# A change to a kernel

A Trainium2 kernel in Tile. Each change is traced through the code before it is run; then its result is given, and at the end why.

## The inputs

From the reference program:

~~~python
D_MODEL = 1024
BATCH = 1
SEQ = 256
DEPTH = 2
N_MEM = 256
D_MIX = D_MODEL
CONV_HEADS = 4
CONV_DIM = D_MIX // 4
CONV_WIDTH = 3
REC_HEADS = 4
REC_DIM = D_MIX // 2
REC_HEAD_DIM = REC_DIM // REC_HEADS
REC_EXPAND = 128
REC_FDIM = REC_HEADS * REC_EXPAND
CHUNK = 64
POOL_DIM = D_MIX - CONV_DIM - REC_DIM
POOL_WINDOWS = (2, 4, 8, 16)
POOL_GROUP = POOL_DIM // len(POOL_WINDOWS)
D_IN = 3 * CONV_DIM + 2 * REC_FDIM + 2 * REC_DIM + POOL_DIM
CA_HEADS = 4
CA_HEAD_DIM = D_MODEL // CA_HEADS
D_FF = 2816
ALPHA = (2.0 * DEPTH) ** 0.25
BETA = (8.0 * DEPTH) ** -0.25
LN_EPS = 1e-5
RMS_EPS = 1e-6
kernel_name = 'hymba_style_conv_hgrn2_pool_hybrid'
_drawn_inputs = setup_inputs
def setup_inputs(seed: int = 0) -> dict:
    key = jax.random.key(seed)
    ks = jax.random.split(key, 24)
    f32 = jnp.float32
    nrm = lambda k, shp, sc: jax.random.normal(k, shp, f32) * sc
    return {
        'x': nrm(ks[0], (BATCH, SEQ, D_MODEL), 1.0),
        'mem': nrm(ks[1], (BATCH, N_MEM, D_MODEL), 1.0),
        'ffn1_gate': nrm(ks[2], (DEPTH, D_MODEL, D_FF), BETA * D_MODEL ** -0.5),
        'ffn1_up': nrm(ks[3], (DEPTH, D_MODEL, D_FF), BETA * D_MODEL ** -0.5),
        'ffn1_down': nrm(ks[4], (DEPTH, D_FF, D_MODEL), BETA * D_FF ** -0.5),
        'w_in': nrm(ks[5], (DEPTH, D_MODEL, D_IN), D_MODEL ** -0.5),
        'conv_w': nrm(ks[6], (DEPTH, CONV_WIDTH, CONV_DIM), CONV_WIDTH ** -0.5),
        'rec_lb': nrm(ks[7], (DEPTH, REC_FDIM), 0.5),
        'rec_norm_g': 1.0 + nrm(ks[8], (DEPTH, REC_DIM), 0.02),
        'pool_w': nrm(ks[9], (DEPTH, len(POOL_WINDOWS), POOL_GROUP, POOL_GROUP), POOL_GROUP ** -0.5),
        'pool_scale': 1.0 + nrm(ks[10], (DEPTH, POOL_DIM), 0.02),
        'w_out': nrm(ks[11], (DEPTH, D_MIX, D_MODEL), BETA * D_MIX ** -0.5),
        'ca_q': nrm(ks[12], (DEPTH, D_MODEL, D_MODEL), D_MODEL ** -0.5),
        'ca_k': nrm(ks[13], (DEPTH, D_MODEL, D_MODEL), D_MODEL ** -0.5),
        'ca_v': nrm(ks[14], (DEPTH, D_MODEL, D_MODEL), BETA * D_MODEL ** -0.5),
        'ca_o': nrm(ks[15], (DEPTH, D_MODEL, D_MODEL), BETA * D_MODEL ** -0.5),
        'ffn2_gate': nrm(ks[16], (DEPTH, D_MODEL, D_FF), BETA * D_MODEL ** -0.5),
        'ffn2_up': nrm(ks[17], (DEPTH, D_MODEL, D_FF), BETA * D_MODEL ** -0.5),
        'ffn2_down': nrm(ks[18], (DEPTH, D_FF, D_MODEL), BETA * D_FF ** -0.5),
        'ln_g': 1.0 + nrm(ks[19], (DEPTH, 4, D_MODEL), 0.02),
        'ln_b': nrm(ks[20], (DEPTH, 4, D_MODEL), 0.02),
    }
def setup_inputs(seed=0):
    import zlib
    import numpy as np
    out = dict(_drawn_inputs(seed))
    spreads = {}
    factors = {'rec_norm_g': 8.0, 'pool_scale': 8.0}
    for name, (base, spread) in spreads.items():
        noise = np.random.default_rng([zlib.crc32(name.encode()), seed]).standard_normal(out[name].shape)
        drawn = base * np.exp(spread * noise) if base else spread * noise
        out[name] = __import__('jax').numpy.asarray(drawn.astype(out[name].dtype))
    for name, factor in factors.items():
        out[name] = (out[name] * factor).astype(out[name].dtype)
    return out
~~~

## The kernel

This version passes the check below. Parts that the changes do not touch are left out, as marked.

~~~python
from contextlib import ExitStack, nullcontext
import concourse.bass as bass
import concourse.tile as tile
from concourse import mybir
from concourse._compat import with_exitstack
from concourse.masks import make_identity
F32 = mybir.dt.float32
F32R = mybir.dt.float32r
U8 = mybir.dt.uint8
AF = mybir.ActivationFunctionType
ALU = mybir.AluOpType
AX = mybir.AxisListType
E = mybir.EngineType
PSUM = bass.MemoryType.PSUM
P = 128
DEPTH = 2
SEQ = 256
DM = 1024
DFF = 2816
NT = SEQ // P
NK = DM // P
HEADS = 4
ALPHA = (2.0 * DEPTH) ** 0.25
LN_EPS = 1e-5
RMS_EPS = 1e-6
CHUNK = 512
LEVELS = (1, 2, 4, 8, 16, 32, 64)
WINDOWS = (2, 4, 8, 16)
PAD = 16
class Halves:
    def __init__(self):
        self.tiles = [None, None]
    def __getitem__(self, at):
        k = at[1]
        if isinstance(k, slice):
            n = k.start // 4
            return self.tiles[n][(at[0], slice(k.start - 4 * n, k.stop - 4 * n), *at[2:])]
        return self.tiles[k // 4][(at[0], k % 4, *at[2:])]
class Weights:
    def __init__(self, hi, lo, per, todo):
        self.hi, self.lo, self.per, self.todo = hi, lo, per, todo
    def at(self, k, cols):
        j, kk = divmod(k, self.per)
        return self.hi[j][:, kk, cols], self.lo[j][:, kk, cols]
@with_exitstack
def model(ctx: ExitStack, tc: tile.TileContext, t: dict, out: bass.AP):
    nc = tc.nc
    cst = ctx.enter_context(tc.tile_pool(name="cst", bufs=1))
    wp = ctx.enter_context(tc.tile_pool(name="wp", bufs=1))
    sm = ctx.enter_context(tc.tile_pool(name="sm", bufs=2))
    ps = ctx.enter_context(tc.tile_pool(name="ps", bufs=4, space=PSUM))
    def acc(shape=(P, 2, SEQ), tag="acc"):
        return ps.tile(list(shape), F32, tag=tag, name=tag)
    loads, normed, lows = [], [], []
    def split(hi, lo, src):
        nc.scalar.copy(hi, src)
        lows.append(nc.vector.tensor_tensor(lo, src, hi.bitcast(F32), op=ALU.subtract))
    def load(src, k0, nk, c0, ncol, fine=False, dealt=False, across=False):
        hi, lo, todo = [], [], []
        step = 2048 // ncol
        for a in range(k0, k0 + nk, step):
            half = step // 2
            raw = [
                wp.tile([P, 1024], F32, tag="raw", name="raw", bufs=6).rearrange("p (k c) -> p k c", c=ncol)
                for _ in range(2)
            ]
            part = 1 if fine else half
            for b in range(0, step, part):
                to = raw[b // half][:, b % half : b % half + part, :]
                if dealt:
                    c, u = divmod(a // 2, 2)
                    at = slice(c * CHUNK + 2 * P * b, c * CHUNK + 2 * P * (b + 1))
                    rows = src[at, c0 : c0 + ncol].rearrange("(p u) c -> p u c", u=2)[:, u, :]
                    loads.append(nc.sync.dma_start(to[:, 0, :], rows))
                elif across:
                    rows = src[:, c0 : c0 + ncol].rearrange("(p k) c -> p k c", p=P)
                    loads.append(nc.sync.dma_start(to, rows[:, a + b : a + b + part, :]))
                else:
                    loads.append(nc.sync.dma_start(
                        to, src[(a + b) * P : (a + b + part) * P, c0 : c0 + ncol].rearrange("(k p) c -> p k c", p=P)
                    ))
            for s in range(2):
                h = wp.tile([P, 1024], F32R, tag="whi", name="whi", bufs=8)
                w = wp.tile([P, 1024], F32R, tag="wlo", name="wlo", bufs=8)
                h = h.rearrange("p (k c) -> p k c", c=ncol)
                w = w.rearrange("p (k c) -> p k c", c=ncol)
                r = raw[s]
                if fine:
                    todo += [(h[:, b, :], w[:, b, :], r[:, b, :]) for b in range(half)]
                else:
                    split(h, w, r)
                hi.append(h)
                lo.append(w)
        return Weights(hi, lo, half, todo)
    def halves(a):
        return a.rearrange(
            "p (h c) -> p h c" if len(a.shape) == 2 else "p r (h c) -> p r h c", h=2
        )
    def product(o, w, x, start, stop, more=False):
        x = x.rearrange("p (h c) -> p c h" if len(x.shape) == 2 else "p r (h c) -> p r c h", h=2)
        o = o.rearrange("p (c h) -> p c h" if len(o.shape) == 2 else "p r (c h) -> p r c h", h=2)
        nc.tensor.matmul(o, w, x, start=start, stop=stop, skip_group_check=more)
    def sums(o):
        return o.rearrange("p (c h) -> p h c" if len(o.shape) == 2 else "p r (c h) -> p r h c", h=2)
    def mm_cols(w, cols, x):
        o = acc()
        for k in range(NK - 1):
            product(o, w.at(k, cols)[0], x[:, k], k == 0, False)
        for k in range(NK):
            product(o[:, 0, :], w.at(k, cols)[1], x[:, k, 0, :], False, False)
        product(o, w.at(NK - 1, cols)[0], x[:, NK - 1], False, True)
        return sums(o)
    def add(dst, o):
        dst = dst if len(dst.shape) == 3 else halves(dst)
        nc.scalar.copy(dst, o[:, 1])
        nc.vector.tensor_tensor(dst, o[:, 0], dst, op=ALU.add)
    def mm_rows(o, xh, xl, wh, wl, start, stop, more=False):
        product(o, xh, wh, start, False, more)
        product(o, xh, wl, False, False, more)
        product(o, xl, wh, False, stop, more)
    def tok(i):
        return slice(i * P, (i + 1) * P)
    prm = cst.tile([P, 32], F32, name="prm")
    invc = cst.tile([P, 2, PAD], F32, name="invc")
    lbs = cst.tile([P, DEPTH, HEADS], F32, name="lbs")
    oml = cst.tile([P, DEPTH, HEADS], F32, name="oml")
    nhalf = cst.tile([P, 16], F32, name="nhalf")[:, 0:HEADS]
    h = [cst.tile([P, DM], F32, name=f"h{i}") for i in range(NT)]
# ... lines 129 to 131 left out
    idn = cst.tile([P, P], F32, name="idn")
    make_identity(nc, idn)
    pdn = cst.tile([P, P], F32, name="pdn")
    nc.gpsimd.tensor_copy(pdn.rearrange("p (r b) -> p b r", b=4), idn.rearrange("p (b r) -> p b r", b=4))
    jdn = cst.tile([P, P], F32, name="jdn")
    nc.gpsimd.memset(jdn, 0.0)
    nc.gpsimd.affine_select(
        out=jdn, in_=jdn, compare_op=ALU.not_equal, fill=1.0, base=1 - P, pattern=[[1, P]], channel_multiplier=1
    )
    xT = cst.tile([P, NK, 2, SEQ], F32R, name="xT")
    mT = Halves()
    xTh, xTl = xT[:, :, 0, :], xT[:, :, 1, :]
    early_rows, early_memory = (cst.tile([P, 2048], F32, tag=f"mT{n}", name=f"early{n}") for n in range(2))
    kTh = cst.tile([P, NK, SEQ], F32R, name="kTh")
    kTl = cst.tile([P, NK, SEQ], F32R, name="kTl")
    def transposed_half(src, i, j, dh, dl, unit=idn, keep=None):
        pt = acc((P, 4, P))
        for k in range(4):
            nc.tensor.transpose(pt[:, k, :], src[:, (4 * j + k) * P : (4 * j + k + 1) * P], unit)
        split(dh[:, 4 * j : 4 * j + 4, tok(i)], dl[:, 4 * j : 4 * j + 4, tok(i)], pt)
        if keep:
            nc.scalar.copy(keep[j], pt)
    def transposed(src, i, dh, dl, unit=idn, keep=None):
        for j in range(2):
            transposed_half(src, i, j, dh, dl, unit, keep)
    def load_memory(mp, behind):
        m = early_memory.rearrange("p (b j k) -> p k b j", b=8, k=NK)
        with tc.issue_after(behind.ins):
            for a in range(4):
                nc.gpsimd.dma_start(
                    early_memory[a * 32 : a * 32 + 32].rearrange("p (b f) -> p b f", b=8),
                    t["mem"][0, :, a * 256 : (a + 1) * 256].rearrange("(b i) f -> i b f", i=32),
                )
        def later():
            for n in range(2):
                turned = mp.tile([P, NT, CHUNK], F32, tag="up", name="turned", bufs=1)
                for k in range(2):
                    nc.vector.transpose(
                        turned[:, k, :].rearrange("p (k b j) -> p k b j", k=2, j=32),
                        m[:, 4 * n + 2 * k : 4 * n + 2 * k + 2],
                    )
                mT.tiles[n] = cst.tile([P, 4, 2, SEQ], F32R, tag=f"mT{n}", name=f"mT{n}")
                for k in range(2):
                    d = slice(4 * n + 2 * k, 4 * n + 2 * k + 2)
                    split(mT[:, d, 0, :], mT[:, d, 1, :], turned[:, k, :].rearrange("p (k t) -> p k t", k=2))
        return later
    wpool = cst.tile([P, DEPTH, 2, P], F32, name="wpool")
    consts = cst.tile([P, 256], F32, name="consts")
    idc = consts[:, 0:32]
    masks = consts[:, 32:72].bitcast(U8).rearrange("p (b n c) -> p b n c", b=NT, c=16)
    nc.gpsimd.memset(nhalf, -0.5)
    cw = prm[:, 0:12].rearrange("p (l k j) -> p l k j", l=DEPTH, j=2)
    ng = prm[:, 20:28].rearrange("p (l h) -> p l h", l=DEPTH)
    psc = prm[:, 28:32].rearrange("p (l j) -> p l j", l=DEPTH)
    def small_parameters(op):
        spare = early_rows[:, 0:DM]
        rows = spare[:, 0:P]
        nc.gpsimd.memset(rows, 0.0)
        nc.gpsimd.dma_start(rows[0:12, :], t["conv_w"].rearrange("l k (j p) -> (l k j) p", p=P))
        nc.gpsimd.dma_start(rows[12:20, :], t["rec_lb"].rearrange("l (h p) -> (l h) p", p=P))
        nc.gpsimd.dma_start(rows[20:28, :], t["rec_norm_g"].rearrange("l (h p) -> (l h) p", p=P))
        nc.gpsimd.dma_start(rows[28:32, :], t["pool_scale"].rearrange("l (j p) -> (l j) p", p=P))
        nc.gpsimd.memset(wpool, 0.0)
        for g in range(2):
            q = slice(g * 64, g * 64 + 64)
            nc.gpsimd.dma_start(
                wpool[q, :, :, q].rearrange("r l j c -> r (l j) c"),
                t["pool_w"].rearrange("l (j g) r c -> g r (l j) c", g=2)[g],
            )
        narrow = [c for c in LEVELS if c < 32]
        mf = spare[:, P : P + NT * len(narrow) * 64].rearrange("p (b n c) -> p b n c", b=NT, c=64)
        nc.gpsimd.memset(mf, 1.0)
        for b in range(NT):
            for n, c in enumerate(narrow):
                m = mf[:, b, n, :].rearrange("p (a c) -> p a c", c=c)
# ... lines 207 to 218 left out
        cnt = op.tile([P, 2, PAD], F32, name="cnt", bufs=1)
        wcol = op.tile([P, 2], F32, name="wcol", bufs=1)
# ... lines 221 to 226 left out
        def later():
            pt = acc((P, P))
            nc.tensor.transpose(pt, rows, idn)
            nc.vector.tensor_copy(prm, pt[:, 0:32])
            for j in range(2):
                nc.vector.tensor_scalar_min(cnt[:, j, :], cnt[:, j, :], wcol[:, j : j + 1])
            nc.vector.reciprocal(invc, cnt)
            lb = [prm[:, 12:16], prm[:, 16:20]]
            mx = op.tile([P, HEADS], F32, name="mx", bufs=1)
            nc.vector.tensor_tensor(mx, lb[0], lb[1], op=ALU.max)
            e = op.tile([P, DEPTH, HEADS], F32, name="e", bufs=1)
            s = op.tile([P, HEADS], F32, name="s", bufs=1)
            for l in range(DEPTH):
                nc.vector.tensor_tensor(e[:, l, :], lb[l], mx, op=ALU.subtract)
            nc.scalar.activation(e, e, AF.Exp)
            nc.vector.tensor_tensor(s, e[:, 0, :], e[:, 1, :], op=ALU.add)
            nc.vector.reciprocal(s, s)
            for l in range(DEPTH):
                nc.vector.tensor_tensor(e[:, l, :], e[:, l, :], s, op=ALU.mult)
            nc.vector.tensor_tensor(lbs[:, 0, :], e[:, 0, :], e[:, 0, :], op=ALU.subtract)
            nc.vector.tensor_tensor(s, e[:, 0, :], e[:, 1, :], op=ALU.add)
            nc.vector.tensor_tensor(lbs[:, 1, :], s, e[:, 0, :], op=ALU.subtract)
            nc.vector.tensor_scalar(oml, lbs, -1.0, 1.0, op0=ALU.mult, op1=ALU.add)
        return later, made
    def ln_params(l, n):
        g = wp.tile([P, DM], F32, tag="lng", name="lng")
        b = wp.tile([P, DM], F32, tag="lnb", name="lnb")
        nc.sync.dma_start(g, t["ln_g"][l, n : n + 1, :].to_broadcast([P, DM]))
        nc.sync.dma_start(b, t["ln_b"][l, n : n + 1, :].to_broadcast([P, DM]))
        return g, b
    squares = kTh[:, 4:8, :].rearrange("p k c -> p (k c)")
    def finish(mm, y, scale, gb, units, last=False, junk=None):
        g, b = gb
        for i in range(NT):
            st = sm.tile([P, 4, 6], F32, tag="st", name="st")
            pieces, size = [slice(0, 512), slice(512, DM)], 512
            if last and i == NT - 1:
                pieces, size = [slice(0, 512), slice(512, 768), slice(768, DM)], 256
                c = slice(512, DM)
                v = halves(h[i][:, c])
                nc.vector.scalar_tensor_tensor(v, v, ALPHA / scale, sums(y[i][1]), op0=ALU.mult, op1=ALU.add)
            for c in pieces:
                n = c.start // 512
                v = halves(h[i][:, c])
                if len(pieces) == 3 and n:
                    o = acc((P, 256))
                    mm(i, n, slice(c.start - 512, c.stop - 512), o, None)
                    nc.vector.tensor_tensor(v, v, sums(o), op=ALU.add)
                else:
                    mm(
                        i, n, slice(0, 512), None,
                        None if last or not i or not n else lambda: transposed(h[0], 0, xTh, xTl, units[0]),
                    )
                    nc.vector.scalar_tensor_tensor(
                        v, v, ALPHA / scale, sums(y[i][n]), op0=ALU.mult, op1=ALU.add,
                        accum_out=None if junk is None else st[:, n, 0:1],
                    )
                for d in range(c.start, c.stop, size):
                    if junk is None:
                        nc.vector.bn_stats(st[:, d // size, :], h[i][:, d : d + size])
            mv = sm.tile([P, 2], F32, tag="mv", name="mv")
            rs = sm.tile([P, 1], F32, tag="rs", name="rs")
            if junk is not None:
                nc.vector.tensor_scalar(
                    mv[:, 0:1], st[:, 0, 0:1], st[:, 1, 0:1], -1.0 / DM, op0=ALU.add, op1=ALU.mult
                )
                nc.scalar.activation(junk, h[i], AF.Square, bias=mv[:, 0:1], accum_out=mv[:, 1:2])
                nc.vector.tensor_scalar(rs, mv[:, 1:2], 1.0 / DM, LN_EPS / scale / scale, op0=ALU.mult, op1=ALU.add)
            else:
                nc.vector.bn_aggr(mv, st[:, 0 : DM // size, :])
                nc.vector.tensor_scalar_add(rs, mv[:, 1:2], LN_EPS / scale / scale)
            nc.gpsimd.tensor_tensor(rs, rs, nhalf[:, 0:1], op=ALU.pow)
            cs = [slice(0, 512), slice(512, DM)]
            for c in cs:
                nc.vector.scalar_tensor_tensor(
                    h[i][:, c], h[i][:, c], mv[:, 0:1], g[:, c],
                    op0=ALU.subtract if junk is None else ALU.add, op1=ALU.mult,
                )
            for c in pieces:
                normed.append(nc.vector.scalar_tensor_tensor(
                    h[i][:, c], h[i][:, c], rs, b[:, c], op0=ALU.mult, op1=ALU.add
                ))
                if last:
# ... lines 310 to 312 left out
    def project_back(slabs, late, gb, scale, unit, between=lambda: None):
# ... lines 314 to 316 left out
        def mm(u, i, k, n):
            if u not in made:
                made[u] = slabs[u]()
            w, xh, xl = made[u]
            wh, wl = w.at(k, slice(n * 512, n * 512 + 512))
            mm_rows(
                y[i][n], xh[:, k, tok(i)], xl[:, k, tok(i)], wh, wl,
                u == 0 and k == 0, u == total - 1 and k == 1,
            )
        for u in range(total - late):
# ... lines 327 to 331 left out
        def tail(i, n, cols, alone, between):
            for u in range(total - late, total):
                if between is not None and u == total - late + 1:
                    between()
                for k in range(2):
                    mm(u, i, k, n)
        return finish(tail, y, scale, gb, (unit, unit), junk=squares if unit is pdn else None)
    def ffn(l, name, n, pend=None, last=False, early=None):
        gate, up, down = (t[f"{name}_{x}"][l] for x in ("gate", "up", "down"))
        with tc.tile_pool(name="ffn", bufs=2, reuse_waits="tile") as fp:
            acts = []
            def act_tiles():
                ah = fp.tile([P, 4, SEQ], F32R, tag="ah", name="ah", bufs=3)
                al = fp.tile([P, 4, SEQ], F32R, tag="al", name="al", bufs=3)
                return ah, al
            def products(o, w, i, k):
                wh, wl = w.at(k, slice(0, CHUNK))
                mm_rows(o, xTh[:, k, tok(i)], xTl[:, k, tok(i)], wh, wl, k == 0, k == NK - 1)
            def all_products(w):
                o = [acc((P, CHUNK)) for _ in range(NT)]
                for a in range(0, NK, 2):
                    for i in range(NT):
                        for k in range(a, a + 2):
                            products(o[i], w, i, k)
                return o
            def activations():
                return fp.tile([P, NT, CHUNK], F32, tag="sg", name="sg", bufs=1)
            def ordered(v):
                return v.rearrange("p (a k j) -> p a k j", a=4, j=32)
            def in_order(o):
                return o.rearrange("p (a j k) -> p a k j", a=4, j=32)
            def activate(s, i, og):
                nc.scalar.activation(ordered(s[:, i, :]), in_order(og), AF.Silu)
            def gated(s, i, ou):
                v = ordered(s[:, i, :])
                nc.vector.tensor_tensor(v, in_order(ou), v, op=ALU.mult)
            def turn(s):
                ah, al = act_tiles()
                x = fp.tile([P, 4, NT, P], F32, tag="dealt", name="dealt", bufs=1)
                for a in range(4):
                    nc.sync.dma_start(x[a * 32 : a * 32 + 32], s[:, :, a * P : (a + 1) * P])
                d = fp.tile([P, NT, 4, P], F32, tag="up", name="square", bufs=1)
                for i in range(NT):
                    nc.vector.transpose(
                        d[:, i].rearrange("p k (b r) -> p b k r", b=4),
                        x[:, :, i, :].rearrange("p b (k j) -> p b k j", k=4),
                    )
                d = d.rearrange("p i k t -> p k i t")
                split(*(y.rearrange("p k (i t) -> p k i t", i=NT) for y in (ah, al)), d)
                return ah, al
            def first():
                s = activations()
                wg = load(gate, 0, NK, 0, CHUNK, fine=pend is None)
                wu = load(up, 0, NK, 0, CHUNK) if pend is not None else None
                if pend is None:
                    idle = kTh[:, 0:2, :].rearrange("p k c -> p (k c)")
                    nc.vector.memset(idle.bitcast(F32), 0.0)
                    def busy(n):
                        for _ in range(n):
                            nc.tensor.matmul(blank, idle[:, 0:P], idle, start=True, stop=True)
                    with tc.manual_schedule(engines={E.Activation, E.DVE, E.PE}):
                        blank = acc((P, 512), "dn")
                        og = [acc((P, CHUNK), "dn") for _ in range(NT)]
                        def group(k, *tiles):
                            wh, wl = wg.at(k, slice(0, CHUNK))
                            for i in tiles:
                                xh, xl = xTh[:, k, tok(i)], xTl[:, k, tok(i)]
                                product(og[i], xh, wh, k == 0, False)
                                product(og[i], xl, wh, False, False)
                                product(og[i], xh, wl, False, k == NK - 1)
                        def turn_x(i, j):
                            pt = acc((P, 4, P))
                            for k in range(4):
                                nc.tensor.transpose(pt[:, k, :], h[i][:, (4 * j + k) * P : (4 * j + k + 1) * P], pdn)
                            whole.append((q[(2, 3, 0, 1)[2 * i + j]], pt))
                            return lambda: split(
                                *(x[:, 4 * j : 4 * j + 4, tok(i)] for x in (xTh, xTl)), pt
                            )
# ... lines 410 to 412 left out
                        busy(1)
                        parts.append(turn_x(0, 1))
                        busy(1)
                        parts.append(turn_x(1, 0))
                        parts.append(turn_x(1, 1))
                        parts[0]()
                        split(*wg.todo[0])
                        split(*wg.todo[1])
                        parts[2]()
                        split(*wg.todo[2])
                        parts[1]()
                        split(*wg.todo[3])
                        parts[3]()
                        group(0, 0)
# ... lines 427 to 429 left out
                        for k in range(2, NK):
                            if k + 2 < NK:
                                split(*wg.todo[k + 2])
                            if k < 6:
                                nc.scalar.copy(*whole[k - 2])
                            group(k, 0, 1)
                    wu = load(up, 0, NK, 0, CHUNK)
                    bx.extend(blocks_of_x())
                    ou = all_products(wu)
# ... lines 439 to 441 left out
                else:
                    for i in range(NT):
# ... lines 444 to 448 left out
                        for k in range(NK):
                            if i == 0 and k == NK // 2:
                                pend(q[0:2])
                            products(ou, wu, i, k)
                        gated(s, i, ou)
                return turn(s)
            def hidden(c0, between=lambda: None):
                s = activations()
                o = all_products(load(gate, 0, NK, c0, CHUNK))
                for i in range(NT):
                    activate(s, i, o[i])
                between()
                o = all_products(load(up, 0, NK, c0, CHUNK))
                for i in range(NT):
                    gated(s, i, o[i])
                return turn(s)
            def blocks_of_x():
                for n, i, j in ((2, 0, 0), (3, 0, 1)) if early is None else ():
                    part = (slice(None), slice(4 * j, 4 * j + 4), tok(i))
                    nc.vector.tensor_tensor(q[n], xTh[part].bitcast(F32), xTl[part].bitcast(F32), op=ALU.add)
                parts = [
                    tuple(y[:, 2 * n : 2 * n + 2, :].rearrange("p k (h t) -> p (k h) t", t=P) for y in (kTh, kTl))
                    for n in range(4)
                ]
                for n, o, a, b, op in (
                    (0, 1, 0, 1, ALU.subtract), (2, 0, 2, 0, ALU.subtract), (1, 2, 1, 2, ALU.subtract), (3, 3, 3, 2, ALU.add)
                ):
                    nc.vector.tensor_tensor(q[o], q[a], q[b], op=op)
                    split(*parts[n], q[o])
                return parts
            def by_seven(c0, bx, between):
                def rows_by_columns(r):
                    return r.rearrange("p (k c) -> p k c", c=CHUNK)
                def pieces(*tags):
                    return [
                        rows_by_columns(
                            (fp if "spare" in g else wp).tile([P, DM], F32, tag=g, name="raw", bufs=6 if g == "raw" else 1)
                        )
                        for g in tags
                    ]
                def block(m, j, to):
                    for i in range(2):
                        k = 4 * j + 2 * i
                        loads.append(nc.sync.dma_start(
                            to[i], m[k * P : (k + 2) * P, c0 : c0 + CHUNK].rearrange("(k p) c -> p k c", p=P)
                        ))
                    return to
                homes = [("spare0", "spare1"), ("lng", "lnb"), ("raw", "raw")]
                n = sevens.index(c0 // CHUNK)
                w00 = block(gate, 0, pieces(*homes[n % 3]))
                w01 = block(up, 0, pieces(*homes[(n + 1) % 3]))
                w10 = block(gate, 1, pieces("spare2", "raw"))
                def parts_of(r, plus=None):
                    hi, lo = [], []
                    for i in range(2):
                        if plus is not None:
                            nc.vector.tensor_tensor(r[i], r[i], plus[i], op=ALU.add)
                        h = wp.tile([P, 1024], F32R, tag="whi", name="whi", bufs=8)
                        w = wp.tile([P, 1024], F32R, tag="wlo", name="wlo", bufs=8)
                        h, w = (rows_by_columns(x) for x in (h, w))
                        split(h, w, r[i])
                        hi.append(h)
                        lo.append(w)
                    return Weights(hi, lo, 2, [])
                def part_of_x(i, j):
                    d = slice(4 * j, 4 * j + 4)
                    return xTh[:, d, tok(i)], xTl[:, d, tok(i)]
                def run(o, x, w, more=False):
                    for k in range(4):
                        wh, wl = w.at(k, slice(0, CHUNK))
                        mm_rows(o, x[0][:, k, :], x[1][:, k, :], wh, wl, k == 0 and not more, k == 3, more)
                def put(o, a, op, b):
                    nc.vector.tensor_tensor(ordered(o), in_order(a), ordered(b), op=op)
                s = activations()
                ef = fp.tile([P, NT, CHUNK], F32, tag="up", name="halves", bufs=1)
                e, f = ef[:, 0, :], ef[:, 1, :]
                def taken(o, bank):
                    nc.scalar.copy(ordered(o), in_order(bank))
                def more(to, m, j):
                    for i in range(2):
                        k = 4 * j + 2 * i
                        nc.gpsimd.dma_start(
                            to[i], m[k * P : (k + 2) * P, c0 : c0 + CHUNK].rearrange("(k p) c -> p k c", p=P),
                            accum_op=ALU.add,
                        )
                o = [acc((P, CHUNK)) for _ in range(3)]
                run(o[0], part_of_x(0, 0), parts_of(w00))
                taken(s[:, 0, :], o[0])
                run(o[1], bx[0], parts_of(w00, w01))
                more(w01, up, 1)
                run(o[2], part_of_x(0, 1), parts_of(w10))
                between[0]()
                put(s[:, 0, :], o[2], ALU.add, s[:, 0, :])
                w11 = block(up, 1, pieces(*homes[(n + 2) % 3]))
                run(o[0], bx[1], parts_of(w00, w11), True)
                more(w00, gate, 1)
                taken(e, o[0])
                between[1]()
                nc.scalar.activation(s[:, 0, :], s[:, 0, :], AF.Silu)
                put(e, o[1], ALU.subtract, e)
                run(o[0], bx[2], parts_of(w01), True)
                taken(f, o[0])
                o.append(acc((P, CHUNK)))
                run(o[3], bx[3], parts_of(w11))
                put(f, o[1], ALU.subtract, f)
                run(o[0], part_of_x(1, 1), parts_of(w00), True)
                def left():
                    activate(s, 1, o[0])
                    put(e, o[3], ALU.add, e)
                    nc.vector.tensor_tensor(s, s, ef, op=ALU.mult)
                    return turn(s)
                return left
            def last_hidden(c0):
                ah, al = act_tiles()
                s = activations()[:, 0, :].rearrange("p (j c) -> p j c", j=2)
                r = fp.tile([P, NT, CHUNK], F32, tag="up", name="up", bufs=1)[:, 0, :].rearrange("p (j c) -> p j c", j=2)
                for m, o in ((gate, s), (up, r)):
                    w = load(m, 0, NK, c0, 2 * P)
                    for j in range(2):
                        add(o[:, j, :], mm_cols(w, slice(j * P, (j + 1) * P), xT))
                    if m is gate:
                        nc.scalar.activation(s, s, AF.Silu)
                nc.vector.tensor_tensor(s, r, s, op=ALU.mult)
                for j in range(2):
                    split(
                        *(x[:, j, :].rearrange("p (i b r) -> p i b r", i=2, b=4) for x in (ah, al)),
                        s[:, j, :].rearrange("p (i r b) -> p i b r", i=2, b=4),
                    )
                return ah, al
            def slab(c, u):
                w = load(down, c * 4 + 2 * u, 2, 0, DM, dealt=c < len(chunks) - 1)
                ah, al = acts[c]
                return w, ah[:, 2 * u : 2 * u + 2, :], al[:, 2 * u : 2 * u + 2, :]
            sevens = (2, 4)
            bx = []
            if early is None:
                d = [fp.tile([P, DM], F32, tag=f"spare{n}", name="quarters", bufs=1) for n in range(2)]
            else:
                d = [wp.tile([P, DM], F32, tag=g, name="quarters") for g in ("lng", "lnb")]
            q = [d[n // 2].rearrange("p (n k t) -> p n k t", n=2, t=P)[:, n % 2] for n in range(4)]
            chunks = [(c, min(CHUNK, DFF - c)) for c in range(0, DFF, CHUNK)]
            def rows_of(a, i, k, m, first, final, cols=slice(0, 512), alone=None):
                w, ah, al = a
                wh, wl = w.at(k, slice(m * 512 + cols.start, m * 512 + cols.stop))
                o = ys[i][m] if alone is None else alone
                mm_rows(o, ah[:, k, tok(i)], al[:, k, tok(i)], wh, wl, first, final)
            def both(c, u):
                a = slab(c, u)
                for i in range(NT):
                    for k in range(2):
                        for m in range(2):
                            apart = last and i == m == k == u == 1 and c == 3
                            rows_of(a, i, k, m, c == u == k == 0, apart)
            todo = [(c, u) for c in range(4) for u in range(2)]
            later = (0, 0, 0, 2, 0, 2) if early is None else (0, 1, 0, 1, 0, 2)
            for c, (c0, ncol) in enumerate(chunks):
                if not c:
                    acts.append(first())
                    ys = [[acc((P, 512), "dn") for _ in range(2)] for _ in range(NT)]
                elif c in sevens:
                    left = by_seven(c0, bx, [lambda: both(*todo.pop(0)), lambda: both(*todo.pop(0))])
                else:
                    acts.append(hidden(c0) if ncol == CHUNK else last_hidden(c0))
                if c == 1 and early is None:
                    bx.extend(blocks_of_x())
                if c == max(sevens) + 1:
                    gb = ln_params(l, n)
                if c == 1 and early is not None:
                    with tc.issue_after(loads[-1].ins):
                        rest = early(fp)
                if c == 3 and early is not None:
                    with tc.issue_after(lows[-1].ins):
                        rest[0]()
                    nc.gpsimd.tensor_copy(early_memory[:, 0:2048:256], acts[2][0][:, 0, 0:8].bitcast(F32))
                    turn_memory = load_memory(fp, loads[-1])
                if c == 5 and early is not None:
                    with tc.issue_after(lows[-1].ins):
                        turn_memory()
                if c in sevens:
                    acts.append(left())
                else:
                    for _ in range(later[c]):
                        both(*todo.pop(0))
            end = [slab(4, 0), slab(4, 1), slab(5, 0)]
            def tail(i, m, cols, alone, between):
                for u, a in enumerate(end):
                    if between is not None and u == 1:
                        between()
                    for k in range(2):
                        first = alone is not None and u == 0 and k == 0
                        rows_of(a, i, k, m, first, u == 2 and k == 1, cols, alone)
            return finish(tail, ys, 0.5, gb, (idn, jdn) if name == "ffn1" else (pdn, pdn), last, None if last else squares)
    def keys(l, c, between={}):
        w = load(t["ca_k"][l], 0, NK, c * CHUNK, CHUNK, across=True)
        for p in range(2):
            o = sm.tile([P, 2, SEQ], F32, tag="sums", name="sums", bufs=1)
            for j in range(2):
                between.get(4 * p + 2 * j, lambda: None)()
                add(o[:, j, :], mm_cols(w, slice((2 * p + j) * P, (2 * p + j + 1) * P), mT))
            d = slice(4 * c + 2 * p, 4 * c + 2 * p + 2)
            split(kTh[:, d, :], kTl[:, d, :], o)
    def values(l, c, vh, vl, between={}):
        w = load(t["ca_v"][l], 0, NK, c * CHUNK, CHUNK, across=True)
        for i in range(NT):
            o = acc((P, 512))
            for k in range(NK):
                if k % 2 == 0:
                    between.get(4 * i + k // 2, lambda: None)()
                wh, wl = w.at(k, slice(0, CHUNK))
                mm_rows(o, mT[:, k, 0, tok(i)], mT[:, k, 1, tok(i)], wh, wl, k == 0, k == NK - 1)
            d = slice(c * CHUNK, (c + 1) * CHUNK)
            split(halves(vh[:, i, d]), halves(vl[:, i, d]), sums(o))
    def mixer(l, fill):
        w_in = t["w_in"][l]
        with tc.tile_pool(name="mix", bufs=1, reuse_waits="tile") as mp:
            def columns(c0, ncol, take, behind=lambda p: None, after=None):
                with tc.issue_after(after) if after is not None else nullcontext():
                    w = load(w_in, 0, NK, c0, ncol)
                for j in range(ncol // P):
                    take(j, mm_cols(w, slice(j * P, (j + 1) * P), xT))
                    if j % 2:
                        behind(j // 2)
                    yield
            f = mp.tile([P, NT, HEADS, P], F32, tag="f", name="f")
            q = mp.tile([P, NT, HEADS, P], F32, tag="q", name="q")
            k = mp.tile([P, NT, HEADS, P], F32, name="k")
            v = mp.tile([P, NT, 512], F32, name="v")
            AT = mp.tile([P, NT, HEADS, P], F32, name="AT")
            nc.gpsimd.memset(AT, 0.0)
            square = mp.tile([P, NT, HEADS, 32], F32, name="square")
            def ev_f(p):
                c = slice(2 * p, 2 * p + 2)
                nc.scalar.activation(f[:, :, c, :], f[:, :, c, :], AF.Sigmoid)
                for hh in (2 * p, 2 * p + 1):
                    nc.vector.tensor_scalar(
                        f[:, :, hh, :], f[:, :, hh, :], oml[:, l, hh : hh + 1], lbs[:, l, hh : hh + 1],
                        op0=ALU.mult, op1=ALU.add,
                    )
                nc.vector.tensor_scalar(
                    k[:, :, 2 * p : 2 * p + 2, :], f[:, :, 2 * p : 2 * p + 2, :], -1.0, 1.0,
                    op0=ALU.mult, op1=ALU.add,
                )
            for _ in columns(1280, 512, lambda j, o: add(f[:, :, j, :], o), ev_f, normed[-1].ins):
                pass
            for _ in columns(768, 512, lambda j, o: add(q[:, :, j, :], o)):
                pass
            gb = ln_params(l, 1)
            def values_by_halves():
                w = load(w_in, 0, NK, 1792, 512)
                for i in range(NT):
                    o = acc((P, 512))
                    for kk in range(NK):
                        wh, wl = w.at(kk, slice(0, 512))
                        mm_rows(o, xTh[:, kk, tok(i)], xTl[:, kk, tok(i)], wh, wl, kk == 0, kk == NK - 1)
                        if kk == NK // 2 - 1:
                            yield
                    nc.scalar.copy(halves(v[:, i, :]), sums(o))
                    yield
            def add_forward(dst, o):
                r = mp.tile([P, NT, P], F32, tag="half", name="half")
                nc.scalar.copy(r, o[:, 1])
                nc.vector.tensor_tensor(dst[:, 0:P], o[:, 0, 0], r[:, 0], op=ALU.add)
                nc.vector.tensor_tensor(dst[:, P:], o[:, 0, 1, ::-1], r[:, 1, ::-1], op=ALU.add)
            pu = mp.tile([P, 2, PAD + SEQ], F32, name="pu")
            nc.gpsimd.memset(pu[:, :, 0:PAD], 0.0)
            def window(n, name):
                return mp.tile([P, 2, PAD + SEQ], F32, tag=f"pw{n}", name=name)
            def in_window(n, name):
                return window(n, name).rearrange("p a t -> p (a t)")[:, 0:512]
            cv = [mp.tile([P, 2, SEQ], F32, name=f"cv{j}") for j in range(2)]
            u = mp.tile([P, 2, 2 + SEQ], F32, name="u")
            nc.gpsimd.memset(u[:, :, 0:2], 0.0)
            def ev_g(p):
                nc.scalar.activation(sg[:, 2 * p : 2 * p + 2, :], sg[:, 2 * p : 2 * p + 2, :], AF.Sigmoid)
                for hh in (2 * p, 2 * p + 1):
                    nc.vector.tensor_scalar_mul(sg[:, hh, :], sg[:, hh, :], ng[:, l, hh : hh + 1])
            def between():
                yield from values_by_halves()
                yield from columns(2816, 256, lambda j, o: add_forward(pu[:, j, PAD:], o))
                yield from columns(0, 512, lambda j, o: add_forward(cv[j // 2][:, j % 2, :], o))
                yield from columns(512, 256, lambda j, o: add_forward(u[:, j, 2:], o))
            fill_in = between()
            def products_of_others(n):
                for _ in range(n):
                    next(fill_in)
# ... lines 734 to 736 left out
            def view(x, base, *dims, keep=False):
                return bass.AP(
                    tensor=x.tensor, offset=x.offset + base,
                    ap=[list(x.ap[0])] + [list(d) for d in dims if keep or d[1] > 1],
                )
            other = HEADS * P
            groups = [slice(32 * j, 32 * j + 32) for j in range(4)]
            q1 = mp.tile([P, NT, HEADS, P], F32, name="q1")
            nc.vector.tensor_tensor(q1, q, f, op=ALU.mult)
            qf, kf = q1[:, :, :, :], k[:, :, :, :]
            tots = [f.rearrange("p b h s -> p (b h s)")]
            def earlier_of_k(c):
                kc = mp.tile([P, HEADS, P], F32, tag="kc", name="kc", bufs=2)
                nc.scalar.copy(
                    kc.rearrange("p h (a w c) -> p w (h a) c", w=2, c=c),
                    view(kf, 0, (other + c, 2), (2 * c, HEADS * 64 // c), (1, c), keep=True),
                )
                return kc
            def later_of_q(c):
                qc = in_window(0, "qc").rearrange("p (b t) -> p b t", b=NT)
                nc.scalar.copy(
                    qc.rearrange("p b (a c) -> p b a c", c=c),
                    view(qf, c, (other - c, 2), (2 * c, HEADS * 64 // c), (1, c), keep=True),
                )
                return qc
            def later(j, c):
                at = (j * 32 // c ^ 1) * c
                return slice(at, at + c)
            def of_k(c):
                a = 64 // c
                na, tb = HEADS * a, other // c
                tot = tots[-1]
                k2 = view(kf, 0, (other + c, 2), (2 * c, na), (1, c))
                tk = bass.AP(
                    tensor=tot.tensor, offset=tot.offset + 1,
                    ap=[list(tot.ap[0]), [tb - 1, 2], [2, na]] + ([[0, c]] if c > 1 else []),
                )
                nc.vector.tensor_tensor(k2, k2, tk, op=ALU.mult)
            def of_q(c):
                a = 64 // c
# ... lines 777 to 782 left out
                )
                nc.vector.tensor_tensor(q2, q2, tq, op=ALU.mult)
                if c < 64:
                    nt = mp.tile([P, NT * na], F32, name=f"tot{c}")
                    t2 = tot.rearrange("p (a w) -> p a w", w=2)
                    nc.vector.tensor_tensor(nt, t2[:, :, 0], t2[:, :, 1], op=ALU.mult)
                    tots.append(nt[:, :])
            def attention_within(c, kc, qc=None):
                o = acc((P, HEADS, max(c, 32)), "dn")
                for hh in range(HEADS):
                    for j, g in enumerate(groups):
                        if c < 32:
                            if qc is None:
                                x = view(qf, hh * P + 32 * j + c, (other - c, 2), (2 * c, 16 // c), (1, c))
                            else:
                                x = qc[:, :, hh * 64 + j * 16 : hh * 64 + j * 16 + 16]
                        elif qc is None:
                            x = q1[:, j * 32 // c % 2, hh, later(j, c)]
                        else:
                            x = qc[:, j % 2, hh * 64 + j // 2 * 32 : hh * 64 + j // 2 * 32 + 32]
                        nc.tensor.matmul(o[g, hh, :], kc[:, hh, g], x, start=True, stop=True)
                return o
            def kept(n, c, o):
# ... lines 806 to 815 left out
                else:
                    for at in range(0, P, c):
                        g = slice(at, at + c)
                        nc.scalar.copy(AT[g, at // c % 2, :, later(at // 32, c)], o[g])
            kc = earlier_of_k(1)
            products_of_others(1)
# ... lines 822 to 852 left out
            w_gate = load(w_in, 0, NK, 2304, 512)
            def gate(j, o=None):
                add_forward(sg[:, j, :], mm_cols(w_gate, slice(j * P, (j + 1) * P), xT) if o is None else o)
                if j % 2:
                    ev_g(j // 2)
# ... lines 858 to 861 left out
            AX_ = in_window(1, "AX_").rearrange("p (h t) -> p h t", h=HEADS)
            nc.scalar.copy(AX_, o)
            sg = mp.tile([P, HEADS, SEQ], F32, tag="q", name="sg")
            yr = mp.tile([P, NT, HEADS, P], F32, tag="f", name="yr")
            def recurrence(i):
# ... lines 867 to 872 left out
                ss = sm.tile([P, HEADS], F32, tag="ss", name="ss")
# ... lines 874 to 878 left out
                def scaled():
                    y = yr[:, i].rearrange("p h t -> p (h t)")
                    nc.vector.tensor_tensor(
                        y.rearrange("p (a h j) -> p h a j", a=4, j=32),
                        o.rearrange("p h (a j) -> p h a j", j=32),
                        ss[:, :, None, None].to_broadcast([P, HEADS, 4, 32]), op=ALU.mult,
                    )
                    x = mp.tile([P, 4, HEADS, 32], F32, tag="kc", name="dealt", bufs=2)
                    for a in range(4):
                        nc.sync.dma_start(x[a * 32 : a * 32 + 32], y[:, a * P : (a + 1) * P])
                    return x
# ... lines 890 to 903 left out
            win = mp.tile([P, 2, SEQ], F32, name="win")
# ... lines 905 to 942 left out
            def slab(a):
                return lambda: (load(t["w_out"][l], a, 2, 0, DM), xTh[:, a : a + 2, :], xTl[:, a : a + 2, :])
            return project_back([slab(a) for a in (0, 6, 2, 4)], 3, gb, 1.0, idn)
    def attention(l, pend):
        scale = (DM // HEADS) ** -0.5
        with tc.tile_pool(name="att", bufs=1, reuse_waits="tile") as ap:
            qTh = ap.tile([P, NK, SEQ], F32R, name="qTh")
            qTl = ap.tile([P, NK, SEQ], F32R, name="qTl")
            vh = ap.tile([P, NT, DM], F32R, name="vh")
            vl = ap.tile([P, NT, DM], F32R, name="vl")
            es, pr = [None] * HEADS, [None] * HEADS
            def query(c, between=None):
                with tc.issue_after(normed[-1].ins):
                    w = load(t["ca_q"][l], 0, NK, c * CHUNK, CHUNK)
                for p in range(2):
                    o = sm.tile([P, 2, SEQ], F32, tag="sums", name="sums", bufs=1)
                    for j in range(2):
                        add(o[:, j, :], mm_cols(w, slice((2 * p + j) * P, (2 * p + j + 1) * P), xT))
                    d = slice(4 * c + 2 * p, 4 * c + 2 * p + 2)
                    split(qTh[:, d, :], qTl[:, d, :], o)
                    if between is not None and p == 0:
                        between()
            def weights(hh):
# ... lines 966 to 972 left out
                mx = sm.tile([P, NT], F32, tag="mx", name="mx")
                nc.vector.tensor_reduce(mx, o, axis=AX.X, op=ALU.max)
                nc.vector.tensor_scalar_mul(mx, mx, -scale)
                e = ap.tile([P, NT * SEQ], F32, tag="e", name="e", bufs=2)
                s = sm.tile([P, NT], F32, tag="sum", name="sum")
# ... lines 978 to 988 left out
            def deal(hh):
                e = es[hh]
                x = ap.tile([P, 4, 4, 32], F32, tag="dealt", name="dealt", bufs=2)
                for a in range(4):
                    nc.sync.dma_start(x[a * 32 : a * 32 + 32], e[:, a * P : (a + 1) * P])
                pr[hh] = x
            def turned(hh):
                if hh < 3:
                    pt = sm.tile([P, 2, SEQ], F32, tag="sums", name="square", bufs=1)
                else:
                    pt = ap.tile([P, NT * SEQ], F32, tag="e", name="e", bufs=2).rearrange("p (m t) -> p m t", m=2)
                nc.vector.transpose(pt.rearrange("p m (i b r) -> p b (m i) r", i=2, b=4), pr[hh])
                if hh < 2:
                    pTh = ap.tile([P, NT, SEQ], F32R, tag="pTh", name="pTh", bufs=2)
                    pTl = ap.tile([P, NT, SEQ], F32R, tag="pTl", name="pTl", bufs=2)
# ... lines 1004 to 1034 left out
            def others():
                pT.extend((turned(2), turned(3)))
                for hh in (2, 3):
                    mixed(hh, pT[hh])
            def slab(a):
                return lambda: (load(t["ca_o"][l], a, 2, 0, DM), xTh[:, a : a + 2, :], xTl[:, a : a + 2, :])
            return project_back([slab(a) for a in (0, 2, 4, 6)], 3, gb, 1.0, pdn, others)
    def beginnings(op):
        return small_parameters(op)
# ... lines 1044 to 1050 left out
_INS = [
# ... lines 1052 to 1054 left out
def kernel(**inputs):
# ... lines 1056 to 1060 left out
    for name in _INS:
        a = _np.ascontiguousarray(inputs[name])
        arrays[f"in_{name}_dram"] = a
        args[name] = nc.dram_tensor(
            f"in_{name}_dram", a.shape, mybir.dt.from_np(a.dtype), kind="ExternalInput"
        ).ap()
    out = nc.dram_tensor("out_0_dram", (1, SEQ, DM), F32, kind="ExternalOutput").ap()
# ... lines 1068 to 1072 left out
~~~

## The check

Each version is built for the chip and then run in the instruction-level simulator with its race detector on. The run must end, and the outputs must be finite and agree with the reference within bounds. A version can fail by a data race, a semaphore race, a deadlock, NaN or inf, wrong values, a read of memory that it has not written, or a refusal by the build. The simulator fills memory that was never written with NaN and refuses most reads of bytes that still belong to an earlier tile. Tile gives a tile its slot at its first write; tiles of one tag take their slots in the order in which the code first writes them, while other ready work may be reordered; a deadlock over slots is found when the kernel is built.

## Change 1, to the kernel above

~~~diff
--- before.py
+++ after.py
@@ -162,18 +162,16 @@
                     early_memory[a * 32 : a * 32 + 32].rearrange("p (b f) -> p b f", b=8),
                     t["mem"][0, :, a * 256 : (a + 1) * 256].rearrange("(b i) f -> i b f", i=32),
                 )
-        def later():
-            for n in range(2):
-                turned = mp.tile([P, NT, CHUNK], F32, tag="up", name="turned", bufs=1)
-                for k in range(2):
-                    nc.vector.transpose(
-                        turned[:, k, :].rearrange("p (k b j) -> p k b j", k=2, j=32),
-                        m[:, 4 * n + 2 * k : 4 * n + 2 * k + 2],
-                    )
+        turned = {}
+        def later(n, k):
+            if not k:
+                o = mp.tile([P, DM], F32, tag=("spare2", "spare0")[n], name="turned", bufs=1)
+                turned[n] = o.rearrange("p (k t) -> p k t", t=SEQ)
                 mT.tiles[n] = cst.tile([P, 4, 2, SEQ], F32R, tag=f"mT{n}", name=f"mT{n}")
-                for k in range(2):
-                    d = slice(4 * n + 2 * k, 4 * n + 2 * k + 2)
-                    split(mT[:, d, 0, :], mT[:, d, 1, :], turned[:, k, :].rearrange("p (k t) -> p k t", k=2))
+            o = turned[n][:, k : k + 2]
+            nc.vector.transpose(o.rearrange("p k (b j) -> p k b j", j=32), m[:, 4 * n + k : 4 * n + k + 2])
+            d = slice(4 * n + k, 4 * n + k + 2)
+            split(mT[:, d, 0, :], mT[:, d, 1, :], o)
         return later
     wpool = cst.tile([P, DEPTH, 2, P], F32, name="wpool")
     consts = cst.tile([P, 256], F32, name="consts")
@@ -555,15 +553,21 @@
                 def left():
                     activate(s, 1, o[0])
                     put(e, o[3], ALU.add, e)
-                    nc.vector.tensor_tensor(s, s, ef, op=ALU.mult)
+                    passed.append(nc.vector.tensor_tensor(s, s, ef, op=ALU.mult))
                     return turn(s)
                 return left
-            def last_hidden(c0):
+            def last_hidden(c0, turn=None):
                 ah, al = act_tiles()
                 s = activations()[:, 0, :].rearrange("p (j c) -> p j c", j=2)
                 r = fp.tile([P, NT, CHUNK], F32, tag="up", name="up", bufs=1)[:, 0, :].rearrange("p (j c) -> p j c", j=2)
                 for m, o in ((gate, s), (up, r)):
+                    if turn and m is gate:
+                        with tc.issue_after(passed[-1].ins):
+                            turn(0, 0)
                     w = load(m, 0, NK, c0, 2 * P)
+                    if turn and m is gate:
+                        with tc.issue_after(lows[-1].ins):
+                            turn(0, 2)
                     for j in range(2):
                         add(o[:, j, :], mm_cols(w, slice(j * P, (j + 1) * P), xT))
                     if m is gate:
@@ -574,12 +578,17 @@
                         *(x[:, j, :].rearrange("p (i b r) -> p i b r", i=2, b=4) for x in (ah, al)),
                         s[:, j, :].rearrange("p (i r b) -> p i b r", i=2, b=4),
                     )
+                if turn:
+                    with tc.issue_after(lows[-1].ins):
+                        turn(1, 0)
+                        turn(1, 2)
                 return ah, al
             def slab(c, u):
                 w = load(down, c * 4 + 2 * u, 2, 0, DM, dealt=c < len(chunks) - 1)
                 ah, al = acts[c]
                 return w, ah[:, 2 * u : 2 * u + 2, :], al[:, 2 * u : 2 * u + 2, :]
             sevens = (2, 4)
+            passed, turn_memory = [], None
             bx = []
             if early is None:
                 d = [fp.tile([P, DM], F32, tag=f"spare{n}", name="quarters", bufs=1) for n in range(2)]
@@ -608,7 +617,7 @@
                 elif c in sevens:
                     left = by_seven(c0, bx, [lambda: both(*todo.pop(0)), lambda: both(*todo.pop(0))])
                 else:
-                    acts.append(hidden(c0) if ncol == CHUNK else last_hidden(c0))
+                    acts.append(hidden(c0) if ncol == CHUNK else last_hidden(c0, turn_memory))
                 if c == 1 and early is None:
                     bx.extend(blocks_of_x())
                 if c == max(sevens) + 1:
@@ -621,9 +630,6 @@
                         rest[0]()
                     nc.gpsimd.tensor_copy(early_memory[:, 0:2048:256], acts[2][0][:, 0, 0:8].bitcast(F32))
                     turn_memory = load_memory(fp, loads[-1])
-                if c == 5 and early is not None:
-                    with tc.issue_after(lows[-1].ins):
-                        turn_memory()
                 if c in sevens:
                     acts.append(left())
                 else:
~~~

### Trace

1. The diff, hunk by hunk.
   - `load_memory.later()` becomes `later(n, k)`. The `turned` tile moves from tag "up" to "spare2" (n=0) or "spare0" (n=1), 4096 bytes per partition. One call does one transpose and one split into `mT{n}`.
   - `left` records its product in `passed`.
   - `last_hidden` gains `turn` and calls it four times: (0,0) before the gate load, (0,2) after it, (1,0) and (1,2) at the end.
   - `passed, turn_memory = [], None` is added.
   - The call passes `turn_memory`, and the old call at c == 5 goes.

2. Names. At c=3 with `early`, `turn_memory = load_memory(fp, loads[-1])` binds the local that starts as None, and c=5 passes it on. Without `early` it stays None, so `if turn` skips every call. Does the parameter `turn` hide the function `turn(s)`? Only inside `last_hidden`, which never calls `turn(s)`; `left` and `hidden` see the outer one. `passed` is assigned in `ffn` before the loop, and `left()` runs at c=2 and c=4, so `passed[-1]` exists at c=5. `lows` is nonempty long before. These names hold.

3. Shapes and values. `o = mp.tile([P, DM])` is viewed as [P, 4, 256], because 1024/256 = 4. For (0,0), `o` is slices 0:2 and the input is m[:, 0:2]; for (0,2), 2:4 and m[:, 2:4]; for (1,0), 0:2 and m[:, 4:6]; for (1,2), 2:4 and m[:, 6:8]. Both sides of each transpose are [P, 2, 8, 32]. The removed code used 4n+2k with k in 0,1, which gives the same four ranges. `split(mT[:, d, 0, :], ...)` goes through `Halves`: d = 6:8 gives n = 6//4 = 1 and local 2:4. `mT.tiles[1]` was set in (1,0), so it exists. Every quarter of each mT half is written once, hi and lo, with the same data as before. The operands are SBUF on ScalarE and VectorE. The subtraction's two inputs both start at partition 0, so the Vector engine page's two-quadrant hang does not apply.

4. The slot of "spare2". Who holds it? In `by_seven` for c=4, n=1, and `w10 = block(gate, 1, pieces("spare2", "raw"))` takes it. Its reader is `parts_of(w10)`, whose splits need only "whi"/"wlo" slots and feed `run(o[2], ...)`. No later line names `w10`. The new tile is first written by the (0,0) transpose, which is ordered after `passed[-1]`, the last product of c=4. Nothing in c=4 waits for that transpose, so no cycle forms.

5. The slot of "spare0". For n=1, `w11` uses homes[(1+2)%3] = homes[0], which is spare0 and spare1. Its readers are `parts_of(w00, w11)` as `plus`, and then `parts_of(w11)`; its `more` calls add to w01 and w00, not to w11. Both reads finish before `left` can, because `o[0]` needs the first and `o[3]` the second. The turned tile follows, and `last_hidden` names no spare tile. Sizes agree: [P, DM] F32 before and after, so space does not grow.

6. The slot of mT0. `early_rows` shares tag "mT0" with bufs=1. Its use by `small_parameters` comes at c=1 through `early(fp)`, and the use by its `later` at c=3 through `rest[0]()`. Parts of `small_parameters` are left out, but its call sites precede c=5. The old order also wrote mT0 at c=5; the rest of `last_hidden` and `ln_params` now come after, and they do not touch `early_rows`. The slot can be released.

7. The slot of mT1. `early_memory` shares tag "mT1" with bufs=1, and `m` is a view of it. Formerly both n=1 transposes preceded the first split into mT1. Now (1,0) transposes m[:, 4:6] and splits into mT1, and only then does (1,2) read m[:, 6:8]. Does the first write of mT1 wait on something that waits on it? The ACT copy in split (1,0) needs `early_memory` released, and the release depends on all its accessors, the (1,2) transpose included.

8. What does that (1,2) transpose need? It writes `turned[1][:, 2:4]`, disjoint from slices 0:2, in a tile whose slot the (1,0) transpose already obtained. It reads `early_memory`, filled by DMAs from c=3. Its issue edge comes from `with tc.issue_after(lows[-1].ins):`, evaluated once, before either call. It names the last split of `last_hidden`, not the split of (1,0). So it needs neither mT1 nor the blocked copy.

9. Could DVE order tie them? In code order the lo subtraction of (1,0) precedes the (1,2) transpose on VectorE and waits on the blocked copy. No `manual_schedule` block covers `last_hidden`; in `ffn` it is only in `first`. The scheduler may therefore take the ready transpose first: transpose (1,0), transpose (1,2), release, copy, subtract. Only one new tile of tag mT1 is written, so first-write order does not contradict this. The chain has no cycle. The release also keeps the copy from overwriting unread bytes of `m`.

10. Other edges. (0,0) follows `passed[-1]`, and (0,2) follows the gate load's last split: both are earlier instructions. The edge binds only VectorE, and the ACT copies wait for the transposes by data. Does moving "turned" off "up" disturb that tag? `r` in `last_hidden` now follows "square" directly, and its readers end at the product with `s`, so one waiter fewer remains. Readers of mT, `keys` and `values`, index it after both halves are set. Tile derives the semaphores for all the new accesses.

11. Weighing. Names, ranges and the spare slots close. The riskiest access is the read of m[:, 6:8] traced after mT1's first write into the same slot. It closes because `issue_after(lows[-1].ins)` is evaluated once before both calls, leaving the transpose ready and able to go ahead of the blocked split. The remaining doubt is a builder that cannot take it early, which would be a slot deadlock. The forecast is a pass.

Verdict before the run: it passes the check (chance of passing: 73 in 100).

### Result

The version passed the check. It also gave the right result on a Trainium2 chip.

## Why change 1 passed

A near version deadlocked:

~~~text
DeadlockException: Deadlock detected!
Tile mT1_1458 (needed by I-1460, InstTensorCopy from kernel.py::56) is waiting for a slot of tag 'mT1' (without tag= or offset=, a tile's tag is its name) of pool 'cst' (bufs=1); all of that tag's slots are held by early1_91.
Tile acc_1844 (needed by I-1845, InstMatmult from kernel.py::102) is waiting for a slot of tag 'acc' (without tag= or offset=, a tile's tag is its name) of pool 'ps' (bufs=4); all of that tag's slots are held by acc_1715, acc_1734, acc_1756, acc_1789.
[cut]
~~~

From that version to this one:

~~~diff
--- before.py
+++ after.py
@@ -579,7 +579,8 @@
                         s[:, j, :].rearrange("p (i r b) -> p i b r", i=2, b=4),
                     )
-                for k in (0, 2) if turn else ():
+                if turn:
                     with tc.issue_after(lows[-1].ins):
-                        turn(1, k)
+                        turn(1, 0)
+                        turn(1, 2)
                 return ah, al
             def slab(c, u):
~~~

The rule comes from the near version's message and the code: `mT1` has one slot, and `early_memory` holds it until its last reader has run. In `later`, the call (1, 0) transposes `m[:, 4:6]` and splits into the new `mT1`. That split's copy must wait until the call (1, 2) has read `m[:, 6:8]`. So this second transpose must not wait for anything in the first split.

Here `with tc.issue_after(lows[-1].ins):` evaluates `lows[-1]` once, before `turn(1, 0)`. Both calls hang on the last split of `last_hidden`, and the second transpose can run ahead of the blocked copy.

The near version opened the block inside `for k in (0, 2)`. Its second pass evaluated `lows[-1]` after `split` had appended the subtraction of (1, 0). The transpose then waited for that subtraction, which reads what the copy writes; the copy waited for the slot; the slot waited for the transpose. The message names the first part: `mT1_1458`, needed by an `InstTensorCopy`, with the slot "held by early1_91". The `acc_1844` line is likely a consequence. The passing kernel before the change traced both n=1 transposes ahead of the first split into `mT1`.

The trace in hindsight. The forecast was right. Steps 7 to 9 decided it: the slot shared by `early_memory` and `mT1`, an edge evaluated once, and a transpose free to go ahead of the blocked split. The near version fails at exactly that edge.

Step 10 is false in a side count: "one waiter fewer remains". The removed loop `for n in range(2)` made two tiles of tag "up", so two waiters went. Its "now follows "square" directly" is no change either: the old `turned` tiles came after `last_hidden`, so `r` already did.

The pass settles step 11's doubt whether the scheduler can take the second transpose early. Step 6 rested partly on left-out lines of `small_parameters`.

To carry over. When a one-slot tile is turned piecewise into a tile of the same tag, check that no `issue_after` edge on a later read of the old tile names an instruction that needs the new one; an edge taken from `lows[-1]` depends on when it is evaluated.
